# Where the shared chunk-mask matrix is switched from the banded attention units to the MLA units

A Trainium2 kernel in Tile, reviewed for correctness before it was run.

## The reference

~~~python
import jax, jax.numpy as jnp
from jax import lax
import numpy as np
D_MODEL = 1024
BATCH = 1
SEQ = 1024
DEPTH = 1
CHUNK = 64
LEFT_CHUNKS = 8
BAND = (LEFT_CHUNKS + 1) * CHUNK
Q_BLOCK = 128
MLA_HEADS = 8
MLA_Q_RANK = 256
MLA_KV_RANK = 128
MLA_NOPE = 64
MLA_ROPE = 32
MLA_QK = MLA_NOPE + MLA_ROPE
MLA_V = 64
ROPE_THETA = 10000.0
CA_HEADS = 8
CA_HEAD_DIM = 64
REL_CLIP = 128
D_MIX = MLA_HEADS * MLA_V + CA_HEADS * CA_HEAD_DIM
D_IN = MLA_Q_RANK + MLA_KV_RANK + MLA_ROPE + 3 * CA_HEADS * CA_HEAD_DIM
D_FF = 2816
CONV_WIDTH = 3
N_MOD = 6
EPS = 1e-6
NEG_INF = -1e30
kernel_name = "hybrid_mla_chunkband_convffn_adaln"
def rmsnorm(x, g):
    xf = x.astype(jnp.float32)
    y = xf * lax.rsqrt(jnp.mean(xf * xf, axis=-1, keepdims=True) + EPS)
    return (y * g.astype(jnp.float32)).astype(x.dtype)
def modulate(h, shift, scale):
    return h * (1 + scale[:, None, :]) + shift[:, None, :]
def rope(x, positions):
    half = x.shape[-1] // 2
    inv = jnp.power(ROPE_THETA, -jnp.arange(half, dtype=jnp.float32) / half)
    ang = positions.astype(jnp.float32)[..., None] * inv
    cos = jnp.cos(ang)[:, :, None, :]
    sin = jnp.sin(ang)[:, :, None, :]
    xf = x.astype(jnp.float32)
    x1, x2 = xf[..., :half], xf[..., half:]
    out = jnp.concatenate([x1 * cos - x2 * sin, x2 * cos + x1 * sin], axis=-1)
    return out.astype(x.dtype)
def mla_attention(q, k, v):
    B, S, H, Dq = q.shape
    nqb = S // Q_BLOCK
    scale = Dq ** -0.5
    key_chunk = jnp.arange(S) // CHUNK
    qb = q.reshape(B, nqb, Q_BLOCK, H, Dq).swapaxes(0, 1)
    def block(args):
        qi, i = args
        s = jnp.einsum('bqhd,bkhd->bhqk', qi, k,
                       preferred_element_type=jnp.float32) * scale
        q_chunk = (i * Q_BLOCK + jnp.arange(Q_BLOCK)) // CHUNK
        mask = key_chunk[None, :] <= q_chunk[:, None]
        s = jnp.where(mask[None, None], s, NEG_INF)
        p = jax.nn.softmax(s, axis=-1).astype(v.dtype)
        return jnp.einsum('bhqk,bkhd->bqhd', p, v)
    o = lax.map(block, (qb, jnp.arange(nqb)))
    return o.swapaxes(0, 1).reshape(B, S, H * v.shape[-1])
def chunk_attention(q, k, v, rel_bias):
    B, S, H, D = q.shape
    nc = S // CHUNK
    pad = LEFT_CHUNKS * CHUNK
    scale = D ** -0.5
    k_pad = jnp.pad(k, ((0, 0), (pad, 0), (0, 0), (0, 0)))
    v_pad = jnp.pad(v, ((0, 0), (pad, 0), (0, 0), (0, 0)))
    qi = jnp.arange(CHUNK)
    kj = jnp.arange(BAND)
    rel = (pad + qi[:, None]) - kj[None, :]
    bias = rel_bias[:, jnp.clip(rel, -REL_CLIP, REL_CLIP) + REL_CLIP].astype(jnp.float32)
    qc = q.reshape(B, nc, CHUNK, H, D).swapaxes(0, 1)
    def one_chunk(args):
        qch, ci = args
        kb = lax.dynamic_slice_in_dim(k_pad, ci * CHUNK, BAND, axis=1)
        vb = lax.dynamic_slice_in_dim(v_pad, ci * CHUNK, BAND, axis=1)
        s = jnp.einsum('bqhd,bkhd->bhqk', qch, kb,
                       preferred_element_type=jnp.float32) * scale + bias[None]
        valid = kj >= (LEFT_CHUNKS - ci) * CHUNK
        s = jnp.where(valid[None, None, None, :], s, NEG_INF)
        p = jax.nn.softmax(s, axis=-1).astype(vb.dtype)
        return jnp.einsum('bhqk,bkhd->bqhd', p, vb)
    o = lax.map(one_chunk, (qc, jnp.arange(nc)))
    return o.swapaxes(0, 1).reshape(B, S, H * D)
def causal_dwconv(u, w, b):
    S = u.shape[1]
    up = jnp.pad(u, ((0, 0), (CONV_WIDTH - 1, 0), (0, 0)))
    out = up[:, 0:S] * w[0]
    for j in range(1, CONV_WIDTH):
        out = out + up[:, j:j + S] * w[j]
    return out + b
def setup_inputs(seed: int = 0) -> dict:
    key = jax.random.key(seed)
    ks = jax.random.split(key, 24)
    f32 = jnp.float32
    def nrm(k, shape, fan_in):
        return jax.random.normal(k, shape, f32) * (fan_in ** -0.5)
    def gain(k, shape):
        return 1.0 + 0.05 * jax.random.normal(k, shape, f32)
    L = DEPTH
    x = jax.random.normal(ks[0], (BATCH, SEQ, D_MODEL), f32)
    c = jax.random.normal(ks[1], (BATCH, D_MODEL), f32)
    offsets = jax.random.randint(ks[2], (BATCH, 1), 0, 4096, dtype=jnp.int32)
    positions = (offsets + jnp.arange(SEQ, dtype=jnp.int32)[None, :]).astype(jnp.int32)
    return {
        "x": x,
        "c": c,
        "positions": positions,
        "w_ada": nrm(ks[3], (L, D_MODEL, N_MOD * D_MODEL), D_MODEL),
        "b_ada": 0.02 * jax.random.normal(ks[4], (L, N_MOD * D_MODEL), f32),
        "g_attn_norm": gain(ks[5], (L, D_MODEL)),
        "w_in": nrm(ks[6], (L, D_MODEL, D_IN), D_MODEL),
        "g_q_latent": gain(ks[7], (L, MLA_Q_RANK)),
        "g_kv_latent": gain(ks[8], (L, MLA_KV_RANK)),
        "w_q_up": nrm(ks[9], (L, MLA_Q_RANK, MLA_HEADS * MLA_QK), MLA_Q_RANK),
        "w_kv_up": nrm(ks[10], (L, MLA_KV_RANK, MLA_HEADS * (MLA_NOPE + MLA_V)), MLA_KV_RANK),
        "g_mla_q": gain(ks[11], (L, MLA_QK)),
        "g_mla_k": gain(ks[12], (L, MLA_QK)),
        "g_ca_q": gain(ks[13], (L, CA_HEAD_DIM)),
        "g_ca_k": gain(ks[14], (L, CA_HEAD_DIM)),
        "rel_bias": 0.5 * jax.random.normal(ks[15], (L, CA_HEADS, 2 * REL_CLIP + 1), f32),
        "w_out": nrm(ks[16], (L, D_MIX, D_MODEL), D_MIX),
        "g_mlp_norm": gain(ks[17], (L, D_MODEL)),
        "w_up": nrm(ks[18], (L, D_MODEL, 2 * D_FF), D_MODEL),
        "conv_w": nrm(ks[19], (L, CONV_WIDTH, 2 * D_FF), CONV_WIDTH),
        "conv_b": 0.02 * jax.random.normal(ks[20], (L, 2 * D_FF), f32),
        "w_down": nrm(ks[21], (L, D_FF, D_MODEL), D_FF),
    }
def reference(x, c, positions, w_ada, b_ada, g_attn_norm, w_in, g_q_latent, g_kv_latent,
              w_q_up, w_kv_up, g_mla_q, g_mla_k, g_ca_q, g_ca_k, rel_bias, w_out,
              g_mlp_norm, w_up, conv_w, conv_b, w_down):
    B, S, _ = x.shape
    split_pts = [MLA_Q_RANK, MLA_Q_RANK + MLA_KV_RANK, MLA_Q_RANK + MLA_KV_RANK + MLA_ROPE]
    for l in range(DEPTH):
        mod = jnp.dot(jax.nn.silu(c), w_ada[l]) + b_ada[l]
        sh_a, sc_a, g_a, sh_m, sc_m, g_m = jnp.split(mod, N_MOD, axis=-1)
        h = modulate(rmsnorm(x, g_attn_norm[l]), sh_a, sc_a)
        proj = jnp.dot(h, w_in[l])
        q_lat, kv_lat, k_rope, ca_qkv = jnp.split(proj, split_pts, axis=-1)
        q = jnp.dot(rmsnorm(q_lat, g_q_latent[l]), w_q_up[l]).reshape(B, S, MLA_HEADS, MLA_QK)
        kv = jnp.dot(rmsnorm(kv_lat, g_kv_latent[l]), w_kv_up[l]).reshape(B, S, MLA_HEADS, MLA_NOPE + MLA_V)
        k_nope, v = kv[..., :MLA_NOPE], kv[..., MLA_NOPE:]
        k = jnp.concatenate(
            [k_nope, jnp.broadcast_to(k_rope[:, :, None, :], (B, S, MLA_HEADS, MLA_ROPE))], axis=-1)
        q = rmsnorm(q, g_mla_q[l])
        k = rmsnorm(k, g_mla_k[l])
        q = jnp.concatenate([q[..., :MLA_NOPE], rope(q[..., MLA_NOPE:], positions)], axis=-1)
        k = jnp.concatenate([k[..., :MLA_NOPE], rope(k[..., MLA_NOPE:], positions)], axis=-1)
        o_mla = mla_attention(q, k, v)
        ca = ca_qkv.reshape(B, S, 3, CA_HEADS, CA_HEAD_DIM)
        cq = rmsnorm(ca[:, :, 0], g_ca_q[l])
        ck = rmsnorm(ca[:, :, 1], g_ca_k[l])
        cv = ca[:, :, 2]
        o_ca = chunk_attention(cq, ck, cv, rel_bias[l])
        mixed = jnp.dot(jnp.concatenate([o_mla, o_ca], axis=-1), w_out[l])
        x = x + g_a[:, None, :] * mixed
        h = modulate(rmsnorm(x, g_mlp_norm[l]), sh_m, sc_m)
        u = causal_dwconv(jnp.dot(h, w_up[l]), conv_w[l], conv_b[l])
        gate, val = jnp.split(u, 2, axis=-1)
        x = x + g_m[:, None, :] * jnp.dot(jax.nn.silu(gate) * val, w_down[l])
    return x
_drawn_inputs = setup_inputs
def setup_inputs(seed=0):
    import zlib
    import numpy as np
    out = dict(_drawn_inputs(seed))
    spreads = {}
    factors = {'g_attn_norm': 8.0,
     'g_q_latent': 8.0,
     'g_kv_latent': 5.771,
     'g_mla_q': 8.0,
     'g_mla_k': 8.0,
     'g_ca_q': 8.0,
     'g_ca_k': 8.0,
     'conv_b': 18.254,
     'g_mlp_norm': 6.295}
    for name, (base, spread) in spreads.items():
        noise = np.random.default_rng([zlib.crc32(name.encode()), seed]).standard_normal(out[name].shape)
        drawn = base * np.exp(spread * noise) if base else spread * noise
        out[name] = __import__('jax').numpy.asarray(drawn.astype(out[name].dtype))
    for name, factor in factors.items():
        out[name] = (out[name] * factor).astype(out[name].dtype)
    return out
~~~

## The kernel before

This version produced NaN or inf:

~~~text
NonfiniteError: hlc31_1_2_5914 has 7 nonfinite elements, 0.014241536458333334%
~~~

Parts that the change does not touch are left out, as marked.

~~~python
import math
from contextlib import ExitStack
import numpy as np
import concourse.bacc as bacc
import concourse.bass as bass
import concourse.tile as tile
from concourse import mybir
from concourse.bass_utils import run_bass_kernel_spmd
from concourse.masks import make_identity
F32 = mybir.dt.float32
F32R = mybir.dt.float32r
F16 = mybir.dt.float16
BF16 = mybir.dt.bfloat16
I32 = mybir.dt.int32
AF = mybir.ActivationFunctionType
ALU = mybir.AluOpType
AX = mybir.AxisListType
PSUM = bass.MemoryType.PSUM
MUL, ADD, SUB, MIN, MAX = ALU.mult, ALU.add, ALU.subtract, ALU.min, ALU.max
P = 128
D = 1024
S = 1024
NT = S // P
ND = D // P
FF = 2816
NF = FF // P
EPS = 1e-6
BIG = 1e30
QR, KVR, ROPE, NOPE, VD = 256, 128, 32, 64, 64
QK = NOPE + ROPE
HD = 64
NM = QR + KVR + ROPE
GRP = 2
GSTEP, LAG = 2, 4
DEPTH = 2
OFF_S, OFF_V = 400, 200
TB = 1
HI_ON, HL_BUFS = "pa", 3
PSCALE, VSCALE = 2.0 ** 4, 2.0 ** 14
R_CA, R_MLA = 1.35, 0.45
C_C, C_GA, C_GM, C_B, C_GQL, C_GKL = 0, 8, 16, 24, 72, 74
C_CAQ, C_CAK, C_MQ, C_MK = 75, 76, 77, 78
C_INV, C_RQ, C_RK = 79, 95, 127
C_RB = 159
C_CV = 167
NC_PACK = C_CV + 44 * 4
TWO_PI = 2.0 * math.pi
MAGIC = 12582912.0
def _grid(x, q):
    return round(x / q) * q
def layer_kernel(ctx, tc, I, out):
# ... lines 52 to 66 left out
    cst = ctx.enter_context(tc.tile_pool(name="cst", bufs=1))
    dram = ctx.enter_context(tc.tile_pool(name="dram", bufs=1, space=bass.MemoryType.DRAM))
    oT_d = dram.tile([ND, P, S], F32, name="oT_d")
    part_d = dram.tile([NT, P, D], F32, name="part_d")
    ga_d = dram.tile([P, D], F32, name="ga_d")
    x1_d = dram.tile([NT, P, D], F32, name="x1_d")
    g_d = dram.tile([NF, P, S], F32, name="g_d")
    pk = cst.tile([P, NC_PACK], F32, name="pk")
    sp.dma_start(pk[:], I["pack"])
    pos_i = cst.tile([P, NT], I32, name="pos_i")
    sp.dma_start(pos_i[:], I["pos"])
    ident = cst.tile([P, P], F32, name="ident")
    make_identity(nc, ident)
    ones = cst.tile([P, P], F32, name="ones")
    pool.memset(ones[:], 1.0)
    nhalf = cst.tile([P, 1], F32, name="nhalf")
    pool.memset(nhalf[:], -0.5)
    nlps = cst.tile([P, 1], F32, name="nlps")
    pool.memset(nlps[:], -math.log(PSCALE))
    modT = cst.tile([P, 4, ND], F32, name="modT")
    cs = cst.tile([P, ND], F32, name="cs")
    act.activation(cs[:], pk[:, C_C:C_C + ND], AF.Silu)
    gk_ca = cst.tile([P, 1], F32, name="gk_ca")
    dve.scalar_tensor_tensor(gk_ca[:], pk[:, C_CAQ:C_CAQ + 1], -(HD ** -0.5),
                             pk[:, C_CAK:C_CAK + 1], op0=MUL, op1=MUL)
    gk_m = cst.tile([P, 1], F32, name="gk_m")
# ... lines 93 to 99 left out
    right = tc.tile_pool(name="hw", bufs=1, side="right")
    hw = right.__enter__()
    att_pg = tc.tile_pool(name="apg", bufs=1, side="left")
    apg = att_pg.__enter__()
    tabq = apg.tile([P, NT, 64], F32, name="tabq")
    tabk = apg.tile([P, NT, 64], F32, name="tabk")
    kr = apg.tile([P, NT, ROPE], F32, name="kr")
    ssr = cst.tile([P, NT], F32, name="ssr")
    psA = tc.tile_pool(name="psA", bufs=1, space=PSUM)
    ps = psA.__enter__()
    startp = tc.tile_pool(name="start", bufs=1, side="left")
    st = startp.__enter__()
    def rtile(name, shape=(P, 512), dt=F32):
        return apg.tile(list(shape), dt, name=name, tag="R", bufs=4)
    def qtile(name):
        return apg.tile([P, 512], F32, name=name, tag="sq", bufs=2)
    def atile(name):
        return apg.tile([P, 256], F32, name=name, tag="A", bufs=3)
    def pgtile(shape, dt, name):
        return apg.tile(shape, dt, name=name, tag="pg", bufs=6)
    def gemm3(pt, pairs, start=True, stop=True):
        n = len(pairs)
        for i, (sh, sl, mh, ml) in enumerate(pairs):
            pe.matmul(pt, sh, mh, start=(start and i == 0), stop=False)
            pe.matmul(pt, sh, ml, start=False, stop=False)
            pe.matmul(pt, sl, mh, start=False, stop=(stop and i == n - 1))
    trail = []
    def gemm3_f(pt, pairs, step=GSTEP):
# ... lines 128 to 136 left out
    def load_w(name, src, ncol, he="a", ssw=None):
        tiles = []
        for k in range(ND):
            if ncol <= 256:
                w = hw.tile([P, 2, 256], F32R, name=f"{name}s{k}", tag="ws", bufs=16)
                hi, lo = w[:, 0, :ncol], w[:, 1, :ncol]
            else:
                wh = hw.tile([P, 512], F32R, name=f"{name}h{k}", tag="ws", bufs=16)
                wl = hw.tile([P, 512], F32R, name=f"{name}l{k}", tag="ws", bufs=16)
                hi, lo = wh[:, :ncol], wl[:, :ncol]
            for c0 in range(0, ncol, 256):
                c = slice(c0, min(c0 + 256, ncol))
                raw = hw.tile([P, 256], F32, name=f"{name}r{k}_{c0}", tag="wr", bufs=3)
# ... lines 150 to 159 left out
    ssx = cst.tile([P, NT], F32, name="ssx")
    rx = cst.tile([P, NT], F32, name="rx")
    for t in range(NT):
        xt = pgtile([P, D], F32, f"x{t}") if t < 4 else st.tile([P, D], F32, name=f"x{t}", tag="x", bufs=4)
# ... lines 164 to 166 left out
    def load_ada(d):
        for i in range(2):
            w = st.tile([P, D], F32, name=f"adaw_{d}_{i}", tag="wa", bufs=5)
            sp.dma_start(w[:], I["w_ada_a"][d, i])
            wada.append(w)
    csb = st.tile([P, D], F32, name="csb")
    sp.dma_start(csb[:], I["c_rep"])
    act.activation(csb[:], csb[:], AF.Silu)
    bsc = st.tile([P, ND], F32, name="bsc")
    dve.tensor_scalar(bsc[:], pk[:, C_B + 8:C_B + 16], 1.0, None, op0=ADD)
    load_ada(0)
    for t in range(NT):
        xt = xs[t]
        junk = st.tile([P, D], mybir.dt.bfloat16, name=f"xj{t}", tag="hv", bufs=2)
# ... lines 181 to 183 left out
    def rope_tables():
        buf = [st.tile([P, 4, NT, 16], F32, name=f"rt{i}") for i in range(6)]
# ... lines 186 to 206 left out
        pf = cst.tile([P, NT], F32, name="pf")
# ... lines 208 to 241 left out
    def mod_transpose(src, k, h, row, pspool, psum_tag, pb, hpool, tag, tmp, nbuf, heng, leng):
        pt = pspool.tile([P, 512], F32, name=f"ht_ps{row}_{k}_{h}", tag=psum_tag, bufs=pb)
        for j in range(4):
            pe.transpose(pt[:, j * P:(j + 1) * P], src(j), ident[:])
        pg = hpool.tile([P, 2, 512], F32R, name=f"hT{row}_{k}_{h}", tag=tag, bufs=nbuf)
        a, b = modT[:, row, k:k + 1], modT[:, row + 1, k:k + 1]
        v = tmp.tile([P, 512], F32, name=f"hv{row}_{k}_{h}", tag="hv", bufs=2)
# ... lines 249 to 257 left out
    qk0s = ps.tile([P, 1024], F32, name="qk0_s", tag="S", bufs=1)
    qk0t = [ps.tile([P, 512], F32, name=f"qk0_{i}", tag="ST", bufs=2) for i in range(2)]
    qk0 = [qk0s[:, :512], qk0s[:, 512:], qk0t[0][:], qk0t[1][:]]
    for d in range(ND):
        if d + 1 < ND:
            load_ada(d + 1)
        tmp = cst.tile([P, 1], F32, name=f"adat{d}", tag="adat", bufs=2)
# ... lines 265 to 271 left out
        for t in range(NT):
            h, j = divmod(t, 4)
            sl = slice(j * P, (j + 1) * P)
            gemm3(qk0[t // 2][:, (j % 2) * 256:(j % 2 + 1) * 256],
                  [(hT[d, h][:, 0, sl], hT[d, h][:, 1, sl]) + wqk[d]], start=(d == 0 and j % 2 == 0), stop=(d == ND - 1 and j % 2 == 1))
    startp.__exit__(None, None, None)
    act.preload_act_table_set("natural_log_exp_and_others")
    att = tc.tile_pool(name="att", bufs=1, side="left", reuse_waits="tile")
    at = att.__enter__()
    vscale = {}
    def pow2_scale(nm, ssw, b2, n, fac):
        t = cst.tile([P, 3, ND], F32, name=f"vs{nm}")
        dve.tensor_tensor(t[:, 0, :n], ssw, b2, op=MUL)
        pt = ps.tile([P, 512], F32, name=f"vsp{nm}", tag="mm", bufs=2)
# ... lines 286 to 289 left out
        ab = cst.tile([P, 2], F32, name=f"vab{nm}")
# ... lines 291 to 297 left out
    hb = cst.tile([P, ND], F32, name="hb")
    dve.tensor_tensor(hb[:], modT[:, 1, :], modT[:, 1, :], op=MUL)
    hb2 = cst.tile([P, ND], F32, name="hb2")
    dve.tensor_tensor(hb2[:], modT[:, 0, :], modT[:, 0, :], op=MUL)
    dve.scalar_tensor_tensor(hb[:], hb[:], 1.0 / D, hb2[:], op0=MUL, op1=ADD)
    gb2 = cst.tile([P, 1], F32, name="gb2")
    dve.tensor_tensor(gb2[:], pk[:, C_GKL:C_GKL + 1], pk[:, C_GKL:C_GKL + 1], op=MUL)
    def qk_norm(src_psum, nm, qn, j0):
# ... lines 306 to 309 left out
        ss = cst.tile([P, 8], F32, name=f"ss{nm}", tag="ss", bufs=4)
        r = cst.tile([P, 8], F32, name=f"r{nm}", tag="rr", bufs=4)
# ... lines 312 to 323 left out
    def f_qk(p):
# ... lines 325 to 327 left out
        for t in range(0, NT, 2):
            pt = ps.tile([P, 512], F32, name=f"ipq{p}_{t}", tag="mm", bufs=2)
            yield from proj2(pt, t, w, 256)
            qk_norm(pt[:], f"{p}_{t}", qns[p, t // 4], t % 4)
    def v_tile(pl, name, tag, bufs):
        v = pl.tile([P, 4, 2, 3, 64], F16, name=name, tag=tag, bufs=bufs)
# ... lines 334 to 341 left out
    def f_v(pp):
        ssw = cst.tile([P, ND], F32, name=f"ssw{pp}")
        w = load_w(f"wv{pp}_", I["w_v"][pp], 256, ssw=ssw)
        for t in range(0, NT, 2):
# ... lines 346 to 349 left out
            pt = ps.tile([P, 512], F32, name=f"ipv{pp}_{t}", tag="mm", bufs=2)
# ... lines 351 to 361 left out
    def f_ada():
        for m in (2, 3, 4):
            for n in range(4):
                acc = atile(f"aacc{m}_{n}")
                c0 = m * D + n * 256
                for k in range(ND):
# ... lines 368 to 371 left out
                    else:
                        dve.scalar_tensor_tensor(acc[:], w[:], cs[:, k:k + 1], acc[:], op0=MUL, op1=ADD)
                    if k % 2 and k < ND - 1:
                        yield 0
                yield 0
                yield 0
                pt = ps.tile([P, 512], F32, name=f"p_ada{m}_{n}", tag="mm", bufs=2)
# ... lines 379 to 407 left out
    def f_m():
        w = load_w("wm_", I["w_m"], NM)
        lat = {}
        for t in range(NT):
            h, j = divmod(t, 4)
            sl = slice(j * P, (j + 1) * P)
            pt = ps.tile([P, 512], F32, name=f"mp_{t}", tag="mm", bufs=2)
# ... lines 415 to 418 left out
            ss = cst.tile([P, 2], F32, name=f"mss_{t}", tag="ss", bufs=4)
            r = cst.tile([P, 2], F32, name=f"mr_{t}", tag="rr", bufs=4)
# ... lines 421 to 429 left out
            if j == 3:
                for b in range(3):
                    ptt = ps.tile([P, 512], F32, name=f"lt_ps{h}_{b}", tag="mm", bufs=2)
# ... lines 433 to 440 left out
    G = {}
    def g4(shape, dt, name):
        return G["4"].tile(shape, dt, name=name, tag="G4", bufs=8)
    def g3(shape, dt, name):
        return G["3"].tile(shape, dt, name=name, tag="G3", bufs=16)
    mq, mk, mv = {}, {}, {}
    def f_up(gr):
        if gr == 0:
            right.__exit__(None, None, None)
            for i in "4v3":
                G["cm" + i] = tc.tile_pool(name="gp" + i, bufs=1, side="right", reuse_waits="tile")
# ... lines 452 to 462 left out
        ssw = cst.tile([P, 1], F32, name=f"sswm{gr}")
        junk = qtile(f"wkj{gr}")
        act.activation(junk[:, 0:256].rearrange("p (a b) -> p a b", a=4),
                       raw[:].rearrange("p (a b) -> p a b", a=4)[:, :, NOPE:], AF.Square, accum_out=ssw[:])
        vscale["m", gr] = pow2_scale(f"m{gr}", ssw[:], gb2[:], 1, float(KVR))
        sc = vscale["m", gr][0]
        wk = g4([P, 2, 512], F32R, f"wk{gr}")
        hi_of("a", wk[:, 0], raw[:])
        lo_of("p", wk[:, 1], raw[:], wk[:, 0])
        for t in range(NT):
            h, j = divmod(t, 4)
            sl = slice(j * P, (j + 1) * P)
            if t % 2 == 0:
                mq[gr, t // 2] = g3([P, 2, 4, QK], F32, f"qn{gr}_{t}")
                mk[gr, t // 2] = g3([P, 2, 4, QK], F32, f"kn{gr}_{t}")
                mv[gr, t // 2] = v_tile(G["v"], f"vt{gr}_{t}", "Gv", 8)
            pt = ps.tile([P, 512], F32, name=f"qu{gr}_{t}", tag="mm", bufs=2)
            yield from gemm3_f(pt[:, :384], [(latT[k, h][:, 0, sl], latT[k, h][:, 1, sl], wq[k][:, 0, :384], wq[k][:, 1, :384])
                                for k in range(2)])
            raw = rtile(f"uqr{gr}_{t}")
            act.activation(raw[:, :384], pt[:, :384], AF.Copy)
            sq = qtile(f"usq{gr}_{t}")
            act.activation(sq[:, :384], raw[:, :384], AF.Square)
            ss = cst.tile([P, 4], F32, name=f"uss{gr}_{t}", tag="ss", bufs=4)
            r = cst.tile([P, 4], F32, name=f"ur{gr}_{t}", tag="rr", bufs=4)
            dve.tensor_reduce(ss[:], sq[:, :384].rearrange("p (a b) -> p a b", a=4), axis=AX.X, op=ADD)
            rsqrt_mean(r[:], ss[:], QK)
            q_t = mq[gr, t // 2][:, t % 2]
            dve.tensor_tensor(q_t, raw[:, :384].rearrange("p (a b) -> p a b", a=4),
                              r[:].unsqueeze(2).to_broadcast([P, 4, QK]), op=MUL)
            rope_apply(q_t[:, :, NOPE:], q_t[:, :, NOPE:], tabq, t, 4, raw[:, 0:256])
            pt = ps.tile([P, 512], F32, name=f"ku{gr}_{t}", tag="mm", bufs=2)
            yield from gemm3_f(pt[:], [(latT[2, h][:, 0, sl], latT[2, h][:, 1, sl], wk[:, 0], wk[:, 1])])
            p4 = pt[:].rearrange("p (a b) -> p a b", a=4)
            raw = rtile(f"kraw{gr}_{t}")
            r3 = raw[:, :256].rearrange("p (a b) -> p a b", a=4)
            act.activation(r3, p4[:, :, 0:NOPE], AF.Copy)
            v_set(mv[gr, t // 2], slice(2 * (t % 2), 2 * (t % 2) + 2),
                  p4[:, :, NOPE:].rearrange("p (c o) b -> p c o b", c=2), sc)
            s3 = raw[:, 256:512].rearrange("p (a b) -> p a b", a=4)
            act.activation(s3, r3, AF.Square)
            ss = cst.tile([P, 4], F32, name=f"kss{gr}_{t}", tag="ss", bufs=4)
            r = cst.tile([P, 4], F32, name=f"kr{gr}_{t}", tag="rr", bufs=4)
            dve.tensor_reduce(ss[:], s3, axis=AX.X, op=ADD)
            pool.tensor_tensor(ss[:], ss[:], ssr[:, t:t + 1].to_broadcast([P, 4]), op=ADD)
            rsqrt_mean(r[:], ss[:], QK)
            k_t = mk[gr, t // 2][:, t % 2]
            dve.tensor_tensor(k_t[:, :, 0:NOPE], r3, r[:].unsqueeze(2).to_broadcast([P, 4, NOPE]), op=MUL)
            pool.tensor_tensor(k_t[:, :, NOPE:], kr[:, t:t + 1, :].to_broadcast([P, 4, ROPE]),
                               r[:].unsqueeze(2).to_broadcast([P, 4, ROPE]), op=MUL)
    def load_wo(k0, n, he, le):
        ws = []
        for k in range(k0, k0 + 4):
            raw = qtile(f"wor{k}_{n}")
            sl = slice(n * 512, (n + 1) * 512)
            sp.dma_start(raw[:], I["w_out"][k * P:(k + 1) * P, sl])
            w = g4([P, 2, 512], F32R, f"wo{k}_{n}")
            hi_of(he, w[:, 0], raw[:])
            lo_of(le, w[:, 1], raw[:], w[:, 0])
            ws.append(w)
        return ws
    def f_oca():
        for n in range(2):
            ws = load_wo(4, n, "a", "p")
            for t in range(NT):
                lo = rtile(f"cl{t}_{n}", (P, 4, P), F32R)
                hi = rtile(f"ch{t}_{n}", (P, 4, P), F32R)
                sp.dma_start(f32(lo[:]), oT_d[4:8, :, t * P:(t + 1) * P].rearrange("k p t -> p k t"))
                hi_of("a", hi[:], f32(lo[:]))
                lo_of("p", lo[:], f32(lo[:]), hi[:])
                pt = ps.tile([P, 512], F32, name=f"oc{t}_{n}", tag="mm", bufs=2)
                yield from gemm3_f(pt[:], [(hi[:, k], lo[:, k], ws[k][:, 0], ws[k][:, 1]) for k in range(4)])
                o = qtile(f"co{t}_{n}")
                act.activation(o[:], pt[:], AF.Copy)
                sp.dma_start(part_d[t][:, n * 512:(n + 1) * 512], o[:])
    NK, NQ = 3, 2
    kts = [at.tile([P, 2, 512], F32R, name=f"kt{i}") for i in range(NK)]
    qts = [at.tile([P, 2, 512], F32R, name=f"qt{i}") for i in range(NQ)]
    identr = at.tile([P, P], F32R, name="identr")
    dve.tensor_copy(identr[:], ident[:])
    mk_q = at.tile([P, P], F32R, name="mk_q")
    mk_k = at.tile([P, P], F32R, name="mk_k")
    for m_ in (mk_q, mk_k):
        pool.memset(f32(m_[:]), 0.0)
    pool.memset(f32(mk_q[0:1, 0:64]), 1.0)
    pool.memset(f32(mk_q[32:33, 64:128]), 1.0)
    pool.memset(f32(mk_k[32:33, 0:64]), BIG)
    mz = at.tile([P, QK + 4], F32, name="mz")
    for x in kts:
        pool.memset(f32(x[64:65, 1]), 1.0)
    pool.memset(mz[:], 0.0)
    def turned(src, rows, nm):
        pt = ps.tile([P, 512], F32, name=f"{nm}_ps", tag="T", bufs=TB)
        for j in range(4):
            pe.transpose(pt[:rows, j * P:(j + 1) * P], src(j), ident[:])
        return pt
    cnt = [0]
    biases = {}
    kpages = {}
    def load_bias(hd):
        rb = pk[:, C_RB + hd:C_RB + hd + 1]
        raw = at.tile([P, 256], F32, name=f"biasg{hd}", tag="br", bufs=1)[:]
        sp.dma_start(raw, I["bias"][hd])
        bg = at.tile([P, 256], F32R, name=f"bg{hd}", tag="bg", bufs=1)
        dve.tensor_scalar(bg[:], raw, rb, -1.0, op0=SUB, op1=MUL)
        pool.memset(f32(bg[0:64, 192:256]), BIG)
        raw = at.tile([P, 256], F32, name=f"biast{hd}", tag="br", bufs=1)[:]
        sp.dma_start(raw, I["bias_t"][hd])
        dve.tensor_scalar(raw, raw, rb, -1.0, op0=SUB, op1=MUL)
        pool.memset(raw[64:128, 0:64], BIG)
        bt = at.tile([P, 2, 256], F32R, name=f"bt{hd}", tag="bt", bufs=1)
        hi_of("a", bt[:, 0], raw)
        lo_of("p", bt[:, 1], raw, bt[:, 0])
        biases[hd] = bg, bt
    class Unit:
        def __init__(u, n, nm, g, band, odd, vst, dst_d, vs):
            u.n, u.nm, u.g, u.band, u.odd, u.vst, u.dst_d, u.vs = n, nm, g, band, odd, vst, dst_d, vs
            u.q = qts[n % NQ]
            u.k = kts[n % NK]
            kpages[nm, g] = u.k
            u.row, u.slot = (64, 1) if band else (QK, 0)
            order = [0, 1, 2, 3] if g == 0 else ([3, 4, 2, 5, 1, 6, 0, 7] if band else list(range(8)))
            u.blocks = [(b, max(b, 4 * g), min(b + 4, 4 * g + 3) if band else 4 * g + 3) for b in order]
            u.hl = {}
        def kpage(u, b):
            return kpages[u.nm, b // 4]
        def guard(u, j):
            i = 4 * u.g + j
            lo = max(0, i - 4) if u.band else 0
            n = (i - lo + 1) * P
            n0 = max(0, min(4, i + 1) - lo) * P
            n1 = n - n0
            c0 = 512 - n0 if n1 else 0
            segs = [(c0, lo * P, n0, 0)] if n0 else []
            if n1:
                segs.append((512, max(lo, 4) * P - 512, n1, 1))
            q = slice(j * P, (j + 1) * P)
            rows = P if u.band else QK
            with tc.high_priority(offset=OFF_S):
                s = ps.tile([P, 1024], F32, name=f"s{u.nm}_{i}", tag="S", bufs=1)
                last = None
                for x, (c, ko, w, kh) in enumerate(segs):
                    last = pe.matmul(s[:, c:c + w], u.q[:rows, 0, q], kpages[u.nm, kh][:rows, 0, ko:ko + w],
                                     start=True, stop=True)
                if u.band:
                    bg = biases[u.hd][0]
                    w = min(n, 256)
                    pc = [(c0 + n - w, 256 - w, w)] if (n1 == 0 or n1 >= 256) else \
                        [(c0 + n - 256, 0, 128), (c0 + n - 128, 128, 128)]
                    for c, bo, w in pc:
                        last = pe.matmul(s[:, c:c + w], identr[:], bg[:, bo:bo + w], start=False, stop=True,
                                         skip_group_check=True)
                trail.append(last.ins)
                if u.band:
                    if i >= 4:
                        dve.memset(s[64:128, c0:c0 + 64], BIG)
                else:
                    dve.memset(s[0:64, c0 + n - 64:c0 + n], BIG)
                dve.tensor_reduce(mz[:, QK + j:QK + j + 1], s[:, c0:c0 + n], axis=AX.X, op=MIN)
            return sum(w / 2.4 + 12 for _, _, w, _ in segs) + (110 if u.band else 0)
        def mrow(u):
            r = u.row
            with tc.high_priority(offset=OFF_S):
                pt = turned(lambda j: mz[:, QK + j - r:QK + j + 1], r + 1, f"mr{u.nm}_{u.g}")
                act.activation(u.q[r:r + 1, u.slot], pt[r:r + 1], AF.Identity, scale=-1.0, bias=nlps[r:r + 1])
            return 4 * 110
        def st(u, x):
            b, t0, t1 = u.blocks[x]
            w = (t1 - t0 + 1) * P
            kt = u.kpage(b)
            kc = slice((b % 4) * P, (b % 4 + 1) * P)
            qc = slice((t0 - 4 * u.g) * P, (t0 - 4 * u.g) * P + w)
            nm = f"{u.nm}_{u.g}_{b}"
            r = u.row
            with tc.high_priority(offset=OFF_S):
                s = ps.tile([P, 512], F32, name=f"t{nm}", tag="ST", bufs=2)
                todo = []
                if u.band:
                    todo.append((0, w, kt[:, 0, kc], u.q[:, 0, qc]))
                    todo.append((0, w, kt[:r + 1, 1, kc], u.q[:r + 1, 1, qc]))
                    if b >= t0:
                        bt = biases[u.hd][1]
                        wb = min(256, w)
                        todo += [(0, wb, identr[:], bt[:, a, :wb]) for a in range(2)]
                    elif b + 1 >= t0:
                        bt = biases[u.hd][1]
                        todo += [(0, P, identr[:], bt[:, a, P:2 * P]) for a in range(2)]
                    if t1 == b + 4:
                        todo.append((w - P, w, mk_k[:], mk_q[:]))
                else:
                    todo.append((0, w, kt[:r + 1, 0, kc], u.q[:r + 1, 0, qc]))
                    todo.append((0, w, kt[:r, 0, kc], u.q[:r, 1, qc]))
                    todo.append((0, w, kt[:r, 1, kc], u.q[:r, 0, qc]))
                    if b >= t0:
                        todo.append((0, P, mk_k[:], mk_q[:]))
                todo.append(todo.pop(1))
                for y, (c0, c1, l, m) in enumerate(todo):
                    last = pe.matmul(s[:, c0:c1], l, m, start=(y == 0), stop=(y == len(todo) - 1))
                trail.append(last.ins)
                p = at.tile([P, 512], F32, name=f"p{nm}", tag="P", bufs=2)
                act.activation(p[:, :w], s[:, :w], AF.Exp, scale=-1.0)
                hl = at.tile([P, 2, 512], F16, name=f"hl{nm}", tag="HL", bufs=HL_BUFS)
                cnt[0] += 1
                if HI_ON[cnt[0] % len(HI_ON)] == "a":
                    act.activation(hl[:, 0, :w], s[:, :w], AF.Exp, scale=-1.0)
                else:
                    hi_of("p", hl[:, 0, :w], p[:, :w])
                dve.tensor_tensor(hl[:, 1, :w], p[:, :w], hl[:, 0, :w], op=SUB)
                u.hl[x] = hl
            return sum(max(107, (c1 - c0) / 2.4 + 12) for c0, c1, _, _ in todo)
        def val(u, x):
            b, t0, t1 = u.blocks[x]
            w = (t1 - t0 + 1) * P
            c = slice((t0 - 4 * u.g) * P, (t0 - 4 * u.g) * P + w)
            v, y = u.vst(b)
            w1, w2 = (v[:, y, a, u.odd:u.odd + 2].rearrange("p c b -> p (c b)") for a in range(2))
            hl = u.hl.pop(x)
            with tc.high_priority(offset=OFF_V):
                if x == 0:
                    u.pv = ps.tile([P, 512], F32, name=f"pv{u.nm}_{u.g}", tag="pv", bufs=1)
                end = x == len(u.blocks) - 1
                pe.matmul(u.pv[:, c], w1, hl[:, 0, :w], start=(x == 0), stop=False)
                pe.matmul(u.pv[:, c], w1, hl[:, 1, :w], start=False, stop=False)
                last = pe.matmul(u.pv[:, c], w2, hl[:, 0, :w], start=False, stop=end)
                trail.append(last.ins)
                if end:
                    ri = at.tile([P, 512], F32, name=f"ri{u.nm}_{u.g}", tag="ri", bufs=1)
                    r0, r1 = (slice(64, 128), slice(0, 64)) if u.odd else (slice(0, 64), slice(64, 128))
                    act.activation(ri[r0], u.pv[r1], AF.Ln)
                    act.activation(ri[r0], ri[r0], AF.Exp, scale=-1.0)
                    dve.scalar_tensor_tensor(ri[r0], u.pv[r0], vscale[u.vs][1][r0], ri[r0], op0=MUL, op1=MUL)
                    sp.dma_start(u.dst_d[:, u.g * 512:(u.g + 1) * 512], ri[r0])
            return 3 * (w / 2.4 + 3)
    def ca_unit(n, p, o, g):
        u = Unit(n, f"c{p}{o}", g, True, o, lambda b: (vts[p, b // 4], b % 4),
                 oT_d[4 + p][64 * o:64 * o + 64], ("c", p // 2))
        u.hd = 2 * p + o
        def prep():
            with tc.high_priority(offset=OFF_S):
                if g == 0:
                    load_bias(u.hd)
                qn = qns[p, g]
                head = lambda off: lambda j: qn[:, j, off + 64 * o:off + 64 * o + 64]
                pt = turned(head(0), 64, f"q{p}{o}_{g}")
                act.activation(u.q[0:64, 0], pt[0:64], AF.Copy)
                act.activation(u.q[64:128, 0], pt[0:64], AF.Copy)
                dve.tensor_tensor(u.q[0:64, 1], pt[0:64], f32(u.q[0:64, 0]), op=SUB)
                pt = turned(head(128), 64, f"k{p}{o}_{g}")
                gk = gk_ca[0:64]
                act.activation(u.k[0:64, 0], pt[0:64], AF.Copy, scale=gk)
                hi_of("p", u.k[0:64, 1], f32(u.k[0:64, 0]))
                dve.scalar_tensor_tensor(u.k[64:128, 0], pt[0:64], gk, f32(u.k[0:64, 0]), op0=MUL, op1=SUB)
            return 8 * 110
        u.prep = prep
        u.need = [f"qk{p}"] if p else []
        u.needv = [f"v{p // 2}"]
        return u
    def mla_unit(n, gr, hh, g):
        u = Unit(n, f"m{gr}{hh}", g, False, hh % 2,
                 lambda b: (mv[gr, b // 2], 2 * (b % 2) + hh // 2),
                 oT_d[2 * gr + hh // 2][64 * (hh % 2):64 * (hh % 2) + 64], ("m", gr))
        def prep():
            with tc.high_priority(offset=OFF_S):
                if gr == hh == g == 0:
                    pool.memset(f32(mk_k[32:33, 0:64]), 0.0)
                    pool.memset(f32(mk_k[0:1, 64:128]), BIG)
                pt = turned(lambda j: mq[gr, (4 * g + j) // 2][:, j % 2, hh, :], QK, f"mq{gr}{hh}_{g}")
                act.activation(u.q[:QK, 0], pt[:QK], AF.Copy)
                dve.tensor_tensor(u.q[:QK, 1], pt[:QK], f32(u.q[:QK, 0]), op=SUB)
                pt = turned(lambda j: mk[gr, (4 * g + j) // 2][:, j % 2, hh, :], QK, f"mk{gr}{hh}_{g}")
                if gr == 0 and hh < 2:
                    pool.memset(f32(u.k[QK:QK + 1, 0]), 1.0)
                act.activation(u.k[:QK, 0], pt[:QK], AF.Copy, scale=gk_m[:QK])
                dve.scalar_tensor_tensor(u.k[:QK, 1], pt[:QK], gk_m[:QK], f32(u.k[:QK, 0]), op0=MUL, op1=SUB)
            return 8 * 110
        u.prep = prep
        u.need = [f"up{gr}"] if g == 0 else ["up1"]
        u.needv = []
        return u
    fillers = [("v0", f_v(0)), ("qk1", f_qk(1)), ("qk2", f_qk(2)), ("v1", f_v(1)), ("qk3", f_qk(3)),
               ("m", f_m()), ("up0", f_up(0)), ("up1", f_up(1)), ("oca", f_oca())]
    done = set()
    side = [f_ada()]
    nside = [0]
    def fill_step():
        while fillers:
            key, gen = fillers[0]
            try:
                c = next(gen)
            except StopIteration:
                done.add(key)
                fillers.pop(0)
                continue
            if key not in ("v0", "up0", "up1", "oca"):
                nside[0] += c
                while nside[0] > 2000:
                    nside[0] -= 2000
                    next(side[0], None)
            return c
        return None
    def need(keys):
        for k in keys:
            while k not in done:
                fill_step()
                if not fillers:
                    break
    debt = [0.0]
    def pace(cost, ratio):
        debt[0] += cost * ratio
        while debt[0] > 0:
            c = fill_step()
            if c is None:
                debt[0] = 0.0
                return
            debt[0] -= c
    specs = [(ca_unit, p, o, g) for p in range(4) for o in range(2) for g in range(2)]
    specs += [(mla_unit, gr, hh, g) for gr in range(2) for hh in range(4) for g in range(2)]
    units = [f(n, *x) for n, (f, *x) in enumerate(specs)]
    U = len(units)
    late = []
    def ready(u):
        need(u.need)
        return u.prep()
    def value():
        u, x = late.pop(0)
        if x == 0:
            need(u.needv)
        return u.val(x)
    for _ in range(16):
        fill_step()
    ready(units[0])
    for j in range(4):
        units[0].guard(j)
    units[0].mrow()
    for n, u in enumerate(units):
        tasks = []
        if n + 1 < U:
            v = units[n + 1]
            tasks += [lambda v=v: ready(v)] + [lambda j=j, v=v: v.guard(j) for j in range(4)] + [v.mrow]
        nb = len(u.blocks)
        ratio = R_CA if u.band else R_MLA
        for x in range(nb):
            cost = u.st(x)
            late.append((u, x))
            if len(late) > DEPTH:
                cost += value()
            while len(tasks) > 6 * (nb - 1 - x) // nb:
                cost += tasks.pop(0)()
            pace(cost, ratio)
    while late:
        pace(value(), R_MLA)
    need(["oca"])
    for _ in side[0]:
        pass
    wo = [load_wo(0, n, "a", "v" if n else "p") for n in range(2)]
    att.__exit__(None, None, None)
    att_pg.__exit__(None, None, None)
    psA.__exit__(None, None, None)
    G["cm3"].__exit__(None, None, None)
    G["cmv"].__exit__(None, None, None)
    gbp = tc.tile_pool(name="gB", bufs=1, side="right", reuse_waits="tile")
    gb = gbp.__enter__()
    xpool = tc.tile_pool(name="xp", bufs=1, side="left", reuse_waits="tile")
    xp = xpool.__enter__()
    psB = tc.tile_pool(name="psB", bufs=1, space=PSUM, reuse_waits="tile")
    ps2 = psB.__enter__()
    gmbc = xp.tile([P, D], F32, name="gmbc")
    hpl = tc.tile_pool(name="h2p", bufs=1, side="left", reuse_waits="tile")
    h2p = hpl.__enter__()
    tbp = tc.tile_pool(name="tb", bufs=1, side="left", reuse_waits="tile")
    tb = tbp.__enter__()
    B, v0, hpools = {}, {}, [h2p]
    def mod_T(k, h):
        pt = ps2.tile([P, 512], F32, name=f"ht_ps2_{k}_{h}", tag="hT", bufs=2)
        for j in range(4):
            pe.transpose(pt[:, j * P:(j + 1) * P], xn2[4 * h + j][:, k * P:(k + 1) * P], ident[:])
        v = tb.tile([P, 512], F32, name=f"hv2_{k}_{h}", tag="v", bufs=11)
        act.activation(v[:], pt[:], AF.Identity, scale=modT[:, 2, k:k + 1], bias=modT[:, 3, k:k + 1])
        return v
    def bpage(nm, k, v, le):
        pg = hpools[-1].tile([P, 2, 512], F32R, name=f"{nm}_{k}")
        hi_of("a", pg[:, 0], v[:])
        lo_of(le, pg[:, 1], v[:], pg[:, 0])
        B[nm, k] = pg
    ss2 = cst.tile([P, NT], F32, name="ss2")
    r2 = cst.tile([P, NT], F32, name="r2")
    xn2 = {}
    gabc = gb.tile([P, D], F32, name="gabc")
    sp.dma_start(gabc[:], ga_d[:])
    for t in range(NT):
        lo = gb.tile([P, 4, P], F32R, name=f"ol{t}", tag="ol", bufs=3)
        hi = gb.tile([P, 4, P], F32R, name=f"oh{t}", tag="oh", bufs=3)
        sp.dma_start(f32(lo[:]), oT_d[0:4, :, t * P:(t + 1) * P].rearrange("k p t -> p k t"))
        hi_of("a", hi[:], f32(lo[:]))
        lo_of("p", lo[:], f32(lo[:]), hi[:])
        x1 = tb.tile([P, D], F32, name=f"x1_{t}", tag="x1", bufs=6)
        sp.dma_start(x1[:], I["x"][t * P:(t + 1) * P, :])
        pa = gb.tile([P, D], F32, name=f"pa{t}", tag="pa", bufs=3)
        sp.dma_start(pa[:], part_d[t])
        pt = ps2.tile([P, 1024], F32, name=f"op{t}", tag="op", bufs=3)
# ... lines 863 to 881 left out
    bp2 = tc.tile_pool(name="bp2", bufs=1, side="right", reuse_waits="tile")
    hpools.append(bp2.__enter__())
    for k in range(4):
        b12, b22 = mod_T(k, 1), mod_T(k + 4, 1)
        t3 = tb.tile([P, 512], F32, name=f"t3_{k}", tag="v", bufs=11)
# ... lines 887 to 897 left out
    mlp = tc.tile_pool(name="mlp", bufs=1, side="right", reuse_waits="tile")
    mp = mlp.__enter__()
    psC = tc.tile_pool(name="psC", bufs=1, space=PSUM, reuse_waits="tile")
    ps3 = psC.__enter__()
    MB = {"raw": 3, "s": 5, "ws": 7, "c": 2, "u": 2}
    def mt(tag, shape, name, dt=F32):
        return mp.tile(list(shape), dt, name=name, tag=tag, bufs=MB[tag])
    def bank(tag, name, n=1):
        return ps3.tile([P, n * 512], F32, name=name, tag=tag, bufs=1)
# ... lines 907 to 924 left out
    def product(pt, w, b):
        for k in range(4):
            sh, sl = w[:, 0, k * P:(k + 1) * P], w[:, 1, k * P:(k + 1) * P]
            pg = B[b, k]
            pe.matmul(pt, sh, pg[:, 0], start=(k == 0), stop=False)
            pe.matmul(pt, sh, pg[:, 1], start=False, stop=False)
            pe.matmul(pt, sl, pg[:, 0], start=False, stop=(k == 3))
    def conv(c, ch):
        cv = C_CV + 4 * ch
# ... lines 934 to 975 left out
    for h in range(2):
# ... lines 977 to 980 left out
        for j in range(NF):
# ... lines 982 to 990 left out
            for t in range(4):
                sh, sl = g[:, 0, t * P:(t + 1) * P], g[:, 1, t * P:(t + 1) * P]
                for n in range(2):
                    pe.matmul(pts[t][n], sh, w[n][:, 0], start=(j == 0), stop=False)
                    pe.matmul(pts[t][n], sh, w[n][:, 1], start=False, stop=False)
                    pe.matmul(pts[t][n], sl, w[n][:, 0], start=False, stop=(j == NF - 1))
        for t in range(4):
            xt = mt("u", [P, D], f"xo{h}{t}")
# ... lines 999 to 1008 left out
def _inputs(a):
# ... lines 1010 to 1025 left out
    pack = np.concatenate([
        cols(a["c"][0]), cols(f("g_attn_norm")), cols(f("g_mlp_norm")), cols(f("b_ada")),
        cols(f("g_q_latent")), cols(f("g_kv_latent")),
        np.tile(f("g_ca_q"), 2)[:, None], np.tile(f("g_ca_k"), 2)[:, None],
# ... lines 1030 to 1051 left out
def build(arrays):
    nc = bacc.Bacc("TRN2", target_bir_lowering=False, num_devices=1)
    I = {k: nc.dram_tensor(k, v.shape, mybir.dt.from_np(v.dtype), kind="ExternalInput").ap()
         for k, v in arrays.items()}
    out = nc.dram_tensor("out_0_dram", (S, D), F32, kind="ExternalOutput").ap()
# ... lines 1057 to 1066 left out
~~~

## The change

Both kinds of attention unit share one pair of mask operands, `mk_k` and `mk_q`; their product adds `BIG` to the forbidden 64×64 corner of a score block. The banded units mask old keys and the MLA units mask the later chunk of the diagonal block, so `mk_k` is rewritten once when the MLA units begin. The rewrite moves out of `prep`, which runs while the preceding unit is still producing blocks, into the first `st` of the first MLA unit. A `u.first` flag marks that unit.

~~~diff
--- before.py
+++ after.py
@@ -583,8 +583,9 @@
             u.row, u.slot = (64, 1) if band else (QK, 0)
             order = [0, 1, 2, 3] if g == 0 else ([3, 4, 2, 5, 1, 6, 0, 7] if band else list(range(8)))
             u.blocks = [(b, max(b, 4 * g), min(b + 4, 4 * g + 3) if band else 4 * g + 3) for b in order]
             u.hl = {}
+            u.first = False
         def kpage(u, b):
             return kpages[u.nm, b // 4]
         def guard(u, j):
             i = 4 * u.g + j
@@ -634,8 +635,11 @@
             qc = slice((t0 - 4 * u.g) * P, (t0 - 4 * u.g) * P + w)
             nm = f"{u.nm}_{u.g}_{b}"
             r = u.row
             with tc.high_priority(offset=OFF_S):
+                if u.first and x == 0:
+                    pool.memset(f32(mk_k[32:33, 0:64]), 0.0)
+                    pool.memset(f32(mk_k[0:1, 64:128]), BIG)
                 s = ps.tile([P, 512], F32, name=f"t{nm}", tag="ST", bufs=2)
                 todo = []
                 if u.band:
                     todo.append((0, w, kt[:, 0, kc], u.q[:, 0, qc]))
@@ -722,11 +726,8 @@
                  lambda b: (mv[gr, b // 2], 2 * (b % 2) + hh // 2),
                  oT_d[2 * gr + hh // 2][64 * (hh % 2):64 * (hh % 2) + 64], ("m", gr))
         def prep():
             with tc.high_priority(offset=OFF_S):
-                if gr == hh == g == 0:
-                    pool.memset(f32(mk_k[32:33, 0:64]), 0.0)
-                    pool.memset(f32(mk_k[0:1, 64:128]), BIG)
                 pt = turned(lambda j: mq[gr, (4 * g + j) // 2][:, j % 2, hh, :], QK, f"mq{gr}{hh}_{g}")
                 act.activation(u.q[:QK, 0], pt[:QK], AF.Copy)
                 dve.tensor_tensor(u.q[:QK, 1], pt[:QK], f32(u.q[:QK, 0]), op=SUB)
                 pt = turned(lambda j: mk[gr, (4 * g + j) // 2][:, j % 2, hh, :], QK, f"mk{gr}{hh}_{g}")
@@ -735,8 +736,9 @@
                 act.activation(u.k[:QK, 0], pt[:QK], AF.Copy, scale=gk_m[:QK])
                 dve.scalar_tensor_tensor(u.k[:QK, 1], pt[:QK], gk_m[:QK], f32(u.k[:QK, 0]), op0=MUL, op1=SUB)
             return 8 * 110
         u.prep = prep
+        u.first = gr == hh == g == 0
         u.need = [f"up{gr}"] if g == 0 else ["up1"]
         u.needv = []
         return u
     fillers = [("v0", f_v(0)), ("qk1", f_qk(1)), ("qk2", f_qk(2)), ("v1", f_v(1)), ("qk3", f_qk(3)),
~~~

## The check

The check is the build for the chip, then a run in the instruction-level simulator with its race detector on. The run must end, and the outputs must be finite and agree with the reference within bounds. The ways it can end:

A. it passes
B. a data race: two accesses to the same memory (SBUF, PSUM or DRAM) that nothing orders, a PSUM bank conflict among them
C. a semaphore race: a wait that different increments can meet, or an increment or clear that is not ordered with a wait and can change what the wait sees
D. deadlock or hang: instructions wait on each other for ever, whether the build finds the cycle, the simulator stops, or the run times out
E. NaN or inf turns up in an output or on the way
F. wrong values: finite, but they differ from the reference by more than the check allows
G. a read of memory that was never written or still holds another tile's data, or an access out of bounds
H. the build refuses the kernel: no space, an operand or instruction that the hardware rules do not allow, or a check of the builder such as low-precision accumulation
I. the chip stops the program with an error

## The review, before the run

**Cause of the old failure.** The bad tile is `hlc31_1_2`, so unit `c31`, g=1, b=2. Its size is 7 / 0.000142415 = 49152 = 128×384, which matches t0=4, t1=6.
- Band order for g=1 is `[3, 4, 2, 5, 1, 6, 0, 7]`. After x=0, `len(tasks) > 6 * (nb - 1 - x) // nb` is 6 > 5, so `ready` of the first MLA unit ran then.
- The old `prep` therefore rewrote `mk_k` before blocks 2, 1 and 0 had used it with `t1 == b + 4`.
- Block 3 had already used the band mask and block 4 needs none, so block 2 is the first to lose its mask. A handful of unmasked exponentials then overflow fp16. The diagnosis fits exactly.

**New order.** All `st` calls of unit 15 are traced before unit 16's x=0.
- The memsets overwrite the same tile, so Tile orders them after the last band mask matmul (b=0, x=6) and before the first MLA mask matmul.
- Only `st` reads `mk_k`; `guard` masks with `dve.memset`, so nothing needs the earlier write.

**Mask contents.** `mk_q` has row 0, columns 0:64 and row 32, columns 64:128 at one.
- After the switch, `mk_k` row 32 is zero and row 0 is `BIG` on columns 64:128. The product masks keys 64:128 for queries 0:64, correct for a diagonal block.
- MLA adds it under `b >= t0`: blocks 0–3 for g=0 and 4–7 for g=1.

**Flag.** `u.first = False` is in `__init__`, and `gr == hh == g == 0` is true for unit 16 only. No local in `st` shadows `pool`, `f32` or `mk_k`.

**Other tiles rewritten in place, checked for the same hazard.**
- `kts[n % 3]`: `prep` of n+1 runs during n, which reads pages n and n−1. The three are distinct.
- `qts[n % 2]`: the last user is n−1, already traced.
- Ones row `u.k[QK:QK+1, 0]`: written for n=16..19, pages 1, 2, 0, 1, so every page is covered. Later writes stop at row 95.
- `mz`: the previous unit's `mrow` precedes the next unit's guards.
- `bt` and `bg` have one buffer, but each head gets a fresh tile, so slot release orders them. The unit after 15 loads no bias.

**DRAM `oT_d`, the least trusted place.** `need(["up1"])` in unit 16's x=0 also runs one step of `f_oca`, because `fill_step` continues to the next filler.
- That step reads columns 0:128. `c31` g=0 writes them at unit 15, x=1.
- The `c31` g=1 store is traced at unit 16, x=1. Pacing before that is about 2100×0.45 ≈ 950 ns.
- One `f_oca` tile is about 12×213 ≈ 2600 ns. Tile t=4, the first to need g=1 columns, is far off.

**PSUM.** - The first score matmul in `st` covers the full width with `start`, and the MLA mask accumulates on its first 128 columns. In `val`, x=0 is 512 wide for both MLA g values. Banks and tags are unchanged.

**Deadlock.** The memsets take no slot and depend only on earlier code. Pool waits on PE work that does not need those memsets.

**Numerics.** In the MLA units the row maximum comes from high parts only, but its error is well below the fp16 headroom of 65504/16 ≈ 4094, about 8.3 in the exponent. Masked scores give exp(−1e30) = 0. The row sum stays positive for `Ln`.

**Build.** The same two memsets on the same slices were already accepted. Pool writes SBUF here, never PSUM.

What remains is the MLA and MLP stretch after the old stopping point, which the failing run says nothing about.

A 0.83, B 0.03, C 0.01, D 0.02, E 0.04, F 0.04, G 0.02, H 0.01, I 0.00

Forecast: A

## The result

The version produced NaN or inf.

~~~text
NonfiniteError: oT_d_60 has 8192 nan elements, 12.5%
~~~

## The repair

A later version passed the same check. Against the failing version:

~~~diff
--- before.py
+++ after.py
@@ -31,19 +31,19 @@
 HD = 64
 NM = QR + KVR + ROPE
 GRP = 2
 GSTEP, LAG = 2, 4
 DEPTH = 2
 OFF_S, OFF_V = 400, 200
 TB = 1
 HI_ON, HL_BUFS = "pa", 3
 PSCALE, VSCALE = 2.0 ** 4, 2.0 ** 14
-R_CA, R_MLA = 1.35, 0.45
+R_CA, R_MLA = 1.17, 0.42
 C_C, C_GA, C_GM, C_B, C_GQL, C_GKL = 0, 8, 16, 24, 72, 74
 C_CAQ, C_CAK, C_MQ, C_MK = 75, 76, 77, 78
 C_INV, C_RQ, C_RK = 79, 95, 127
 C_RB = 159
 C_CV = 167
 NC_PACK = C_CV + 44 * 4
 TWO_PI = 2.0 * math.pi
 MAGIC = 12582912.0
 def _grid(x, q):
@@ -732,29 +732,32 @@
                 dve.tensor_tensor(u.q[:QK, 1], pt[:QK], f32(u.q[:QK, 0]), op=SUB)
                 pt = turned(lambda j: mk[gr, (4 * g + j) // 2][:, j % 2, hh, :], QK, f"mk{gr}{hh}_{g}")
                 if gr == 0 and hh < 2:
                     pool.memset(f32(u.k[QK:QK + 1, 0]), 1.0)
                 act.activation(u.k[:QK, 0], pt[:QK], AF.Copy, scale=gk_m[:QK])
                 dve.scalar_tensor_tensor(u.k[:QK, 1], pt[:QK], gk_m[:QK], f32(u.k[:QK, 0]), op0=MUL, op1=SUB)
             return 8 * 110
         u.prep = prep
         u.first = gr == hh == g == 0
-        u.need = [f"up{gr}"] if g == 0 else ["up1"]
+        u.need = [f"up{gr}"]
         u.needv = []
         return u
     fillers = [("v0", f_v(0)), ("qk1", f_qk(1)), ("qk2", f_qk(2)), ("v1", f_v(1)), ("qk3", f_qk(3)),
                ("m", f_m()), ("up0", f_up(0)), ("up1", f_up(1)), ("oca", f_oca())]
     done = set()
     side = [f_ada()]
     nside = [0]
+    ca_done = []
     def fill_step():
         while fillers:
             key, gen = fillers[0]
+            if key == "oca" and not ca_done:
+                return None
             try:
                 c = next(gen)
             except StopIteration:
                 done.add(key)
                 fillers.pop(0)
                 continue
             if key not in ("v0", "up0", "up1", "oca"):
                 nside[0] += c
                 while nside[0] > 2000:
@@ -802,18 +805,20 @@
             v = units[n + 1]
             tasks += [lambda v=v: ready(v)] + [lambda j=j, v=v: v.guard(j) for j in range(4)] + [v.mrow]
         nb = len(u.blocks)
         ratio = R_CA if u.band else R_MLA
         for x in range(nb):
             cost = u.st(x)
             late.append((u, x))
             if len(late) > DEPTH:
                 cost += value()
+            if not late[0][0].band:
+                ca_done.append(1)
             while len(tasks) > 6 * (nb - 1 - x) // nb:
                 cost += tasks.pop(0)()
             pace(cost, ratio)
     while late:
         pace(value(), R_MLA)
     need(["oca"])
     for _ in side[0]:
         pass
     wo = [load_wo(0, n, "a", "v" if n else "p") for n in range(2)]
~~~

## Which parts matter

Each of these was run through the same check:

- only the part of the repair at lines 40 to 40 (from `R_CA, R_MLA = 1.35, 0.45`) of the failing version: passed the check
- only the part of the repair at lines 741 to 741 (from `u.need = [f"up{gr}"] if g == 0 else ["up1"]`) of the failing version: produced NaN or inf, as before
- only the part of the repair at lines 749 to 749 (from `def fill_step():`) of the failing version: produced NaN or inf, as before

## Why

The changed lines are not the fault. The tool stopped naming `hlc31_1_2`, and the next error comes from untouched code: the filler `f_oca` can be emitted before the last banded unit's output store.

**What the size says.** 8192 elements at 12.5 % make an access of 65536 = 4×128×128. That is the load in `f_oca`, `oT_d[4:8, :, t * P:(t + 1) * P]`. A unit's store covers only 64×512 = 32768. The other load of that size, `oT_d[0:4, …]`, is emitted after the unit loop has drained `late`. 8192 = 64×128 is one head in one 128-column tile, so one of the eight banded heads was unwritten when the load ran.

**Why nothing orders the two.** Dependencies follow the order in which the Python code emits accesses. A load emitted before the store gets no wait on it; the store waits for the load. The load then reads unwritten DRAM, which the simulator fills with NaN. `fill_step` advances the next generator whenever `pace` has debt, and no line asks whether the banded stores exist yet.

**Which store.** Unit n = 4p + 2o + g, so the head c31 is units 14 and 15. With `DEPTH = 2`, unit 14's store is emitted at unit 15, x=1, and unit 15's at unit 16, x=1. Exactly one head is missing in either of two windows:
- t below 4, loaded after unit 13, x=1, and before unit 15, x=1;
- t of 4 or more, loaded after unit 14, x=1, and before unit 16, x=1.

**Why the filler got there.** The returned costs of a banded head sum to about 6.2 µs for g=0 and 10.3 µs for g=1, or about 131 µs for eight heads. At 1.35 that buys about 177 µs of filler; at 1.17, about 154 µs. The fillers ahead of `oca` stream about 161 µs of matmul columns: five `qk`/`v` passes about 102, `m` about 33, the two `up` passes about 26. This counts three matmuls per pair. It is an estimate, because the lines that set the yielded costs are left out, and the 16 opening `fill_step` calls are not added. It puts the start of `oca` inside the banded phase at 1.35 and after it, or near its end, at 1.17.

**The repair.**
- The ratio line alone passed, so pacing decides the fault. `R_MLA` enters only one `pace` call before the last banded store, so `R_CA` is the likely half; the two were not run apart. This line moves the balance and enforces no order.
- The `u.need` line alone still failed. Early `oca` therefore does not come from `need(["up1"])`. With the ratio line alone, that call is still there and the check passes.
- The part at line 749 inserts only `ca_done = []`, which does nothing by itself. Its failure says nothing about the gate.
- The gate `if key == "oca" and not ca_done`, with the append under `if not late[0][0].band`, is the structural cure. At unit 16, x=0, `late[0]` is still unit 15's last block. At x=1 the store is emitted and then the gate opens. Gate, list and append without the new ratios: not run.

**Not settled.** Which window was hit. The older version has the same filler order yet stopped at unit 15, x=2, first; that does not prove either window.

## On a chip

Yes: the code emits the load ahead of the store, so on a chip too it would take whatever those DRAM bytes held and carry it through `part_d` into the output, most likely as wrong values rather than a sure NaN. This rests on the code and the simulator's message; no chip run is shown.

## The review in hindsight

The review named `oT_d` as the least trusted place and had the store positions right: unit 15, x=1 and unit 16, x=1. It went wrong at "`need(["up1"])` in unit 16's x=0 also runs one step of `f_oca`", followed by "Tile t=4, the first to need g=1 columns, is far off." Both assume that `up1` is still unfinished when unit 16 starts. The filler position was never worked out.

It priced only the pacing inside unit 16, "2100×0.45 ≈ 950 ns", and left out the sixteen earlier units paced at `R_CA`. Adding the costs that `st`, `val`, `guard`, `mrow` and `prep` return, times 1.35, against the fillers' matmul columns gives about 177 against 161 µs. The exact yields are left out, but a margin that thin, with no line tying `oca` to the stores, was enough to withhold the all-clear.

Its account of the old failure and its check of the moved memsets were sound: the error left `hlc31_1_2`.

## What to carry to other kernels

When background work is interleaved by a cost ratio, work out where each consumer can land across the whole schedule, and look for an explicit gate that puts it after its producers. Automatic dependency tracking makes a read wait for writes emitted before it, not for a write emitted later; emitted too early, the read gets whatever is there. A ratio that makes the check pass, as the line with 1.17 and 0.42 did here, does not enforce the order. When a change cures the first error, review the code after the old stopping point as if it were new.
